# A change to a kernel

A Trainium2 kernel in Tile. Each change is traced through the code before it is run; then its result is given, and at the end why.

## The inputs

From the reference program:

~~~python
D_MODEL = 1024
BATCH = 1
SEQ = 1024
DEPTH = 2
GRID_W = 64
CTX_LEN = 256
N_MIXERS = 3
EPS = 1e-6
F32 = jnp.float32
M_EXPAND = 2
M_DI = M_EXPAND * D_MODEL
M_HEADDIM = 64
M_NH = M_DI // M_HEADDIM
M_NG = 8
M_HPG = M_NH // M_NG
M_NS = 128
M_CONV_W = 5
M_CHUNK = 128
M_CONV_CH = M_DI + 2 * M_NG * M_NS
M_IN = M_DI + M_CONV_CH + 2 * M_NH
A_HEADDIM = 64
A_NH = D_MODEL // A_HEADDIM
A_NKV = 4
A_REP = A_NH // A_NKV
A_W = A_NH * A_HEADDIM
A_KW = A_NKV * A_HEADDIM
A_IN = 2 * A_W + 2 * A_KW
A_QBLOCK = 128
ROPE_BASE = 10000.0
S_DI = D_MODEL
S_GROUP = 16
S_NG = S_DI // S_GROUP
S_P = 64
N_A = (DEPTH + N_MIXERS - 1) // N_MIXERS
N_B = (DEPTH + N_MIXERS - 2) // N_MIXERS
N_C = DEPTH // N_MIXERS
kernel_name = 'hybrid_ssd_gqa_s5_diffusion_trunk'
~~~

The reference program's inputs, by name, type and shape:

~~~text
x: float32 [1, 1024, 1024]
c: float32 [1, 1024]
ctx: float32 [1, 256, 1024]
c_ctx: float32 [1024]
norm_w: float32 [2, 1024]
mod_w: float32 [2, 1024, 3072]
mod_b: float32 [2, 3072]
final_norm_w: float32 [1024]
m_in_w: float32 [1, 1024, 6208]
m_conv_w: float32 [1, 5, 4096]
m_conv_b: float32 [1, 4096]
m_a_log: float32 [1, 2, 32]
m_dt_bias: float32 [1, 2, 32]
m_d: float32 [1, 32]
m_norm_w: float32 [1, 2048]
m_out_w: float32 [1, 2048, 1024]
a_in_w: float32 [1, 1024, 2560]
a_q_norm: float32 [1, 64]
a_k_norm: float32 [1, 64]
a_out_w: float32 [1, 1024, 1024]
s_in_w: float32 [0, 1024, 2048]
s_lambda_re: float32 [0, 2, 64, 64]
s_lambda_im: float32 [0, 2, 64, 64]
s_log_step: float32 [0, 2, 64]
s_b_re: float32 [0, 2, 64, 64, 16]
s_b_im: float32 [0, 2, 64, 64, 16]
s_c_re: float32 [0, 2, 64, 16, 64]
s_c_im: float32 [0, 2, 64, 16, 64]
s_d: float32 [0, 1024]
s_glu_w: float32 [0, 1024, 1024]
s_glu_b: float32 [0, 1024]
s_out_w: float32 [0, 1024, 1024]
~~~

## The kernel

This version passes the check below. Parts that the changes do not touch are left out, as marked.

~~~python
import heapq
from contextlib import ExitStack
from types import SimpleNamespace
import concourse.bass as bass
import concourse.tile as tile
from concourse import mybir
FT = mybir.dt.float32
FR = mybir.dt.float32r
I32 = mybir.dt.int32
AF = mybir.ActivationFunctionType
OP = mybir.AluOpType
AX = mybir.AxisListType
PSUM = bass.MemoryType.PSUM
DRAM = bass.MemoryType.DRAM
D = 1024
NT = 10
TOK = 128 * NT
KT = D // 128
EPS = 1e-6
NEVER = -1e30
NG = 8
UW = TOK + 6
CW = TOK + 2
BLOCKS = ((0, 2), (2, 6), (6, 10))
NBLK = ((0, 256), (256, 768), (768, 1280))
SUM_POOL = (0, 1, 2, 3, 5, 6, 8)
WE = 4
SC_ACT, LO_POOL = (1, 4, 7), (0, 3, 6)
ORDER = [("c", 0, q) for q in range(4)] + [("z", 0, 0)]
for g_ in range(1, 8):
    ORDER += [("c", g_, 0), ("c", g_, 1), ("z", 0, 0)] + [("z", 0, 0)] * (g_ in (2, 4, 6)) + [("c", g_, 2), ("c", g_, 3)]
ORDER += [("z", 0, 0)] * 5
NCH, NLAB = 6, 3
URGENT, LATE, DT_RANK = 30., 40., 15.
SWITCH = {"ACT": (8., 1.28), "PE": (15., .2)}
# ... lines 36 to 44 stand in the diff
        self.free, self.ops, self.turns, self.given = dict(rings), [], {}, {}
    def hold(self, ring):
        self.turns[ring] = self.turns.get(ring, 0) + 1
        return SimpleNamespace(ring=ring, users=0, n=self.turns[ring])
    def count(self, ring):
        return self.turns[ring] - 1
    def turn(self, name):
        self.turns[name] = self.turns.get(name, 0) + 1
        return self.turns[name] % 2
    def op(self, eng, f, after=(), rank=0., us=.38, takes=(), uses=(), table=None, move=MOVE, small=False):
        takes = [(h, sum(x.ring == h.ring for x in takes[:i])) for i, h in enumerate(takes)]
        holds = list({id(h): h for h in (*(h for h, _ in takes), *uses)}.values())
        o = SimpleNamespace(eng=eng, f=f, after=[a for a in after if a], rank=rank, us=us, takes=takes, holds=holds,
                            table=table, end=None, n=len(self.ops), move=.05 if small else move)
        for h in holds:
            h.users += 1
        self.ops.append(o)
        return o
    def order(self):
        todo = {}
        for o in self.ops:
            todo.setdefault(o.eng, []).append(o)
        for q in todo.values():
            q.sort(key=lambda o: (o.rank, o.n))
        busy, table, moved, now, started, events = {e: 0. for e in todo}, {}, 0., 0., [], [0.]
        ends = []
        while any(todo.values()):
# ... lines 72 to 77 left out
            for e, q in todo.items():
                if busy[e] > now + 1e-9:
                    continue
                best = None
                for o in q:
                    if best and o.rank > best[0]:
                        break
                    if any(a.end is None or a.end + (0. if a.eng == e else LINK) > now + 1e-9 for a in o.after):
                        continue
                    if any(self.free[h.ring] <= i or h.ring not in ANY and h.n != self.given.get(h.ring, 0) + i + 1
                           for h, i in o.takes):
                        continue
                    r = o.rank + (SWITCH[e][0] if o.table and o.table != table.get(e) else 0.)
                    if best is None or r < best[0]:
                        best = (r, o)
                if not best:
                    continue
                o = best[1]
                q.remove(o)
                for h, _ in o.takes:
# ... lines 98 to 100 left out
                if o.table and o.table != table.get(e):
                    table[e], us = o.table, us + SWITCH[e][1]
                busy[e] = now + us
                o.end = busy[e]
                if e == "SP":
                    moved = max(moved, o.end) + o.move
                    o.end = moved + LAND
                started.append(o)
# ... lines 109 to 114 left out
def rows(ap, parts):
# ... lines 116 to 118 left out
def emit(tc, A, out):
    nc = tc.nc
    V, S, G, T, Q = nc.vector, nc.scalar, nc.gpsimd, nc.tensor, nc.sync
# ... lines 122 to 124 left out
    BIG = right.enter_context(tc.tile_pool(name="big", bufs=1, side="right"))
# ... lines 126 to 135 left out
    def mm3(o, lh, ll, rh, rl, first, last):
        T.matmul(o, lh, rh, start=first, stop=False)
        T.matmul(o, lh, rl, start=False, stop=False)
        T.matmul(o, ll, rh, start=False, stop=last)
    class Ring:
# ... lines 141 to 144 left out
        def split(self, w):
            hi = self.pool.tile([128, 512], FR, tag="whi", bufs=self.parts, name="whi")
            lo = self.pool.tile([128, 512], FR, tag="wlo", bufs=self.parts, name="wlo")
            S.activation(hi, w, AF.Copy)
# ... lines 149 to 163 left out
    normw = P0.tile([128, 2, KT], FT, name="normw")
    cc = P0.tile([128, KT, 2], FT, name="cc")
# ... lines 166 to 168 left out
    gcol = [P0.tile([128, KT, 2], FT, name=f"gcol{i}") for i in range(2)]
    shcol = [P0.tile([128, KT, 2], FT, name=f"shcol{i}") for i in range(2)]
# ... lines 171 to 179 left out
    def mod_cols(i, shift, scale):
        V.tensor_copy(shcol[i], shift)
        V.scalar_tensor_tensor(gcol[i], scale, 1.0, normw[:, i, :, None].to_broadcast([128, KT, 2]),
                               op0=OP.add, op1=OP.mult)
    def both_parts():
        return [BIG.tile([128, KT, TOK], FR, tag=n, name=n) for n in ("inh", "inl")]
# ... lines 186 to 189 left out
    def psum(tag, shape):
        return PS.tile(shape, FT, tag=tag, bufs=PSN[tag], name=tag)
# ... lines 192 to 206 left out
    plan = Plan({"piece": 20, "xt": 4, "raw": 4, "wraw": 2, "mraw": 2, "wparts": 4, "pj": 2, "ub": 2, "ch": NCH, "zs": 2, "tc": 2,
                 "st": 1, "yd": 1, "yo": 1, "xst": 1, "Bt": 1, "PV": 1, "xw": 3, "tm": 1, "lab": NLAB, "W0": 2, "W1": 2, "es": 3})
    pool, begun = {}, []
    def change(name, **kw):
        def swap():
# ... lines 212 to 214 left out
            begun.append(st)
            pool["now"] = st.enter_context(tc.tile_pool(name=name, bufs=1, **kw))
        return swap
    first = [plan.op("-", change("su"), us=0.)]
    X = {}
    def small(rank, dst, src):
        return plan.op("SP", lambda: Q.dma_start(dst, src), [], rank, small=True)
    def sums():
        hold = [plan.hold(n) for n in ("st", "yo", "yd")]
        t, last = {}, None
        bias = P0.tile([128, 2, 16], FT, name="modbc")
        b = small(-990, bias, A["mod_bc"])
        for i in range(32):
            ch, kt = divmod(i, KT)
            hp = plan.hold("piece")
            def bring(i=i, ch=ch, kt=kt):
                if i == 0:
                    X["spare"] = BIG.tile([128, KT * TOK], FT, tag="inh", name="spare")
                w = X["spare"][:, (i % 20) * 512:(i % 20 + 1) * 512]
                Q.dma_start(w, A["mod_w"][0, kt * 128:(kt + 1) * 128, ch * 512:(ch + 1) * 512])
            def product(i=i, ch=ch, kt=kt):
                if i == 0:
                    t["p"] = [psum(n, [128, 4, 2]) for n in ("st", "yo", "yd", "yd")]
                w = X["spare"][:, (i % 20) * 512:(i % 20 + 1) * 512]
                for c in range(4):
                    T.matmul(t["p"][c][:, ch], w[:, c * 128:(c + 1) * 128], cc[:, kt], start=(kt == 0), stop=(kt == KT - 1))
            a = plan.op("SP", bring, first, -900 + i, takes=[hp])
            last = plan.op("PE", product, [a, last], -900 + i, .9, takes=hold if i == 0 else [], uses=hold + [hp])
        def columns():
# ... lines 244 to 248 left out
            mod_cols(0, m[:, 0:KT], m[:, KT:])
            X["inh"], X["inl"] = both_parts()
        return plan.op("DVE", columns, [last, b], -900, 2.2, uses=hold)
    def normalised(t, rank):
        hold, x = plan.hold("ch" if t < NCH else "xt"), {}
# ... lines 254 to 261 left out
        def mean():
            x["r"] = pool["now"].tile([128, 1], FT, tag="rs", bufs=4, name="rsq")
            V.tensor_scalar(x["r"], x["s"], 1.0 / D, EPS, op0=OP.mult, op1=OP.add)
        a = plan.op("SP", bring, first, rank, takes=[hold], move=1.75)
# ... lines 266 to 268 left out
        a = plan.op("DVE", lambda: V.tensor_scalar(x["t"], x["t"], x["r"], None, op0=OP.mult), [a], rank, 1.0, uses=[hold])
        return x, hold, a
    def modulated(b, xs, cols, rank):
        lo, hi = NBLK[b]
        n, j = hi - lo, int(lo == 0)
        for kt in range(KT):
            bank, raw, t = plan.hold("tc"), plan.hold("raw"), {}
            def turn(kt=kt, t=t):
                t["p"] = psum("tc", [128, 512])
# ... lines 278 to 285 left out
            def high(kt=kt, t=t):
                S.activation(X["inh"][:, kt, lo:hi], t["x"], AF.Copy)
            def low(kt=kt, t=t):
                (G if kt in LO_POOL else V).tensor_tensor(X["inl"][:, kt, lo:hi], t["x"], X["inh"][:, kt, lo:hi].bitcast(FT),
                                                          op=OP.subtract)
            w = n > 256
            a = plan.op("PE", turn, [x[2] for x in xs], rank, .11 * len(xs), takes=[bank], uses=[bank] + [x[1] for x in xs])
# ... lines 293 to 303 left out
    rest = [small(-850 + i, *p) for i, p in enumerate(
        [(convw, A["conv_w"]), (convb, A["conv_b"]), (dtbias, A["dt_bias"]), (a_bc, rows(A["a_log"], 128)), (mnw, A["m_norm_w"])] +
# ... lines 306 to 317 left out
    def step_sizes():
        raw, parts = plan.hold("wraw"), [plan.hold("wparts") for _ in range(2)]
# ... lines 320 to 325 left out
        def high(i):
            t[i] = BIG.tile([128, 4, 2, 64], FR, tag="whi", bufs=4, name="wd")
            S.activation(t[i][:, :, 0], halves(i), AF.Copy)
        def low(i):
            V.tensor_tensor(t[i][:, :, 1], halves(i), t[i][:, :, 0].bitcast(FT), op=OP.subtract)
        a = plan.op("SP", bring, [], DT_RANK - 40, takes=[raw])
        ws = []
        for i in range(2):
            b = plan.op("ACT", lambda i=i: high(i), [a], DT_RANK, .41, takes=[parts[i]], uses=[raw])
            ws.append(plan.op("DVE", lambda i=i: low(i), [b], DT_RANK, .42, uses=[raw, parts[i]]))
        done = []
        for b, (lo, hi) in enumerate(NBLK):
            bank, p, last = plan.hold("pj"), {}, None
            w5 = hi - lo > 256
            for kt in range(KT):
                def product(kt=kt, p=p, lo=lo, hi=hi):
                    if not kt:
                        p["p"] = psum("pj", [128, 512])[:, :hi - lo]
                    w, o = t[kt // 4][:, kt % 4], p["p"]
                    if kt:
                        T.matmul(o[0:64], w[:, 0], X["inl"][:, kt, lo:hi], start=False, stop=False)
                    T.matmul(o, w.rearrange("p a b -> p (a b)"), X["inh"][:, kt, lo:hi], start=(kt == 0), stop=(kt == KT - 1))
                    if not kt:
                        T.matmul(o[0:64], w[:, 0], X["inl"][:, kt, lo:hi], start=False, stop=False)
                last = plan.op("PE", product, [last, ws[kt // 4], ready_in[b, kt]], DT_RANK, .47 if w5 else .43,
# ... lines 351 to 357 left out
            a = step("ACT", bias, [last, rest[2]], .68 if w5 else .47, uses=[bank])
            done.append(step("DVE", both, [a], .68 if w5 else .41, uses=[bank]))
        return done
    def decays(a):
        cs = []
        for c0, c1 in ((0, 8), (8, 10)):
            bank, t = plan.hold("tc"), {}
            def turn(c0=c0, c1=c1, t=t):
                t["p"] = psum("tc", [128, 8, 2, 32])
# ... lines 367 to 372 left out
            b = step("PE", turn, a, .08 * (c1 - c0), takes=[bank])
            cs.append(step("DVE", keep, [b], .7 if c1 - c0 > 4 else .3, uses=[bank]))
        aa = step("ACT", lambda: S.activation(a_bc, a_bc, AF.Exp), [rest[3]], .26, table="exp")
# ... lines 376 to 380 left out
        e = [step("ACT", lambda: S.activation(Y["ex"], Y["ex"], AF.Exp), e, .74, table="exp")]
# ... lines 382 to 386 left out
        for k in range(7, 0, -1):
            fs.append((lambda k=k: V.scalar_tensor_tensor(Y["pp"], Y["pp"], 1.0 / (2 * k + 1), Y["zz"], op0=OP.add, op1=OP.mult), .82))
# ... lines 389 to 393 left out
        for d in range(2):
# ... lines 395 to 400 left out
            dAs.append(step("DVE", rate, dt + [aa] + dAs, .48))
# ... lines 402 to 406 left out
        ln = step("ACT", lambda: S.activation(Y["lnd"], Y["lnd"], AF.Ln), ln, .74, table="ln")
        las = []
        for d, name in ((0, "triu"), (1, "tril")):
            bank, t = plan.hold("tc"), {}
            def cum(d=d, name=name, t=t):
                t["p"] = psum("tc", [128, NT, 32])
# ... lines 413 to 417 left out
            b = step("PE", cum, [dAs[d], tr], .55, takes=[bank])
# ... lines 419 to 436 left out
        a = step("DVE", lambda: V.tensor_tensor(te_t, te_t, Y["lnd"], op=OP.add), te + [ln], .82)
        te = step("ACT", lambda: S.activation(te_t, te_t, AF.Exp), [a], .76, table="exp")
        u = step("DVE", lambda: V.tensor_tensor(u_t, Y["lnd"], Y["la"], op=OP.subtract), las + [ln], .82)
        lac = step("DVE", lambda: V.tensor_copy(tab("lac", [128, NT, 2, 32]).rearrange("p c d h -> p d c h"), Y["la"]), las, .5)
        ls, es = [], []
        for c0, c1 in ((0, 4), (4, 8), (8, 10)):
            bank, t = plan.hold("tc"), {}
            def turn(c0=c0, c1=c1, t=t):
# ... lines 445 to 463 left out
    def load(src, after=(), rank=0., raws="wraw"):
# ... lines 465 to 470 left out
            t["hi"] = BIG.tile([128, 512], FR, tag="whi", bufs=4, name="whi")
            t["lo"] = BIG.tile([128, 512], FR, tag="wlo", bufs=4, name="wlo")
            S.activation(t["hi"], t["w"], AF.Copy)
        def low():
            (G if odd else V).tensor_tensor(t["lo"], t["w"], t["hi"].bitcast(FT), op=OP.subtract)
# ... lines 476 to 480 left out
    def project(ct, rank):
        w = [load(A["w_in"][ct, :, h * 512:(h + 1) * 512], rank=rank + .1 * h) for h in range(2)]
        for b, (lo, hi) in enumerate(NBLK):
            bank, t, last = plan.hold("pj"), {}, None
            def product(kt, t=t, lo=lo, hi=hi):
                if kt == 0:
                    t["p"] = psum("pj", [128, 512])[:, :hi - lo]
                k = slice((kt % 4) * 128, (kt % 4 + 1) * 128)
                ws = w[kt // 4][0]
                mm3(t["p"], ws["hi"][:, k], ws["lo"][:, k], X["inh"][:, kt, lo:hi], X["inl"][:, kt, lo:hi], kt == 0,
                    kt == KT - 1)
            for kt in range(KT):
                last = plan.op("PE", lambda kt=kt, f=product: f(kt), [last, w[kt // 4][2], ready_in[b, kt]], rank + .01 * b,
# ... lines 494 to 498 left out
        for lo, hi, pt, bank, mm in project(16 + ct, rank):
# ... lines 500 to 515 left out
    def z_tile(zt, rank):
        for lo, hi, pt, bank, mm in project(zt, rank):
            hold, t = plan.hold("zs"), {}
            def gate(lo=lo, hi=hi, pt=pt, t=t):
# ... lines 520 to 523 left out
    def mix(g, chs, rank):
# ... lines 525 to 528 left out
        def op(eng, f, after, us, **kw):
            seq[0] += .01
            return plan.op(eng, f, after, rank + seq[0], us, **kw)
# ... lines 532 to 535 left out
        def trans(n, c):
            t0, bank, t = tok0(c), plan.hold("tc"), {}
            def turn():
# ... lines 539 to 555 left out
        def state(i):
            bank, t, mms = plan.hold("st"), {}, []
            for d, c in ((0, i), (1, BORD[i])):
# ... lines 559 to 562 left out
                def product(d=d, c=c):
                    if d == 0:
                        t["st"] = psum("st", [128, 2, 4, 64])
                    T.matmul(flat(t["st"][:, d]), s["Bt"][:, c, :], flat(t[d]), start=True, stop=True)
# ... lines 567 to 580 left out
                pv[0] = op("DVE", lambda: V.tensor_tensor(s["PV"][:, i], t["tm"], t["st"], op=OP.add), [a] + mms, .68,
                           uses=[ht, hPV, bank])
# ... lines 583 to 608 left out
            a = op("DVE", lambda: V.tensor_tensor(t["w", 0], t["w", 0], t["w", 1], op=OP.add), [w[1] for w in ws], .75,
                   uses=[w[0] for w in ws])
            a = op("DVE", lambda: V.tensor_tensor(t["w", 0], t["w", 0], t["cb"][:, None, :].to_broadcast([128, 4, 128]),
                                                  op=OP.mult), [a, b], .68, uses=[ws[0][0], bank])
# ... lines 613 to 639 left out
        def y_out(bi, q):
# ... lines 641 to 644 left out
            for d in range(2):
# ... lines 646 to 655 left out
                def outer(d=d, cs=cs):
                    t["y"] = psum("yo", [128, 512])
# ... lines 658 to 662 left out
                e = op("SP", bring, third + [e_op], .8, takes=[he])
                a = op("PE", outer, [pv[0], ac], .23 * len(cs), takes=[hy], uses=[hPV, hc])
                a = op("DVE", weigh, [a, e], .68 if n > 256 else .28, uses=[he, hy])
                last = g == NG - 1 and bi == 2
                eng, E, us = ("DVE", V, .75) if last else ("POOL", G, 1.5)
# ... lines 668 to 675 left out
                if bi == 0 or d == 1:
                    def store(d=d, lo=lo, hi=hi):
                        (S if last else Q).dma_start(y_d[2 * g + q, :, k0 + lo:k0 + hi], t["e", d][:, lo:hi])
                    op("SP", store, [a], .38, uses=[he])
# ... lines 680 to 698 left out
    def mod_later(n, q, rank):
        i, ch = LATER[n]
        both = range(1 + (n < 6))
        for kt in (2 * q, 2 * q + 1):
# ... lines 703 to 711 left out
            a = plan.op("SP", bring, third, rank - 20, takes=[raw])
# ... lines 713 to 720 left out
        b = plan.op("SP", bias, third, rank, takes=[hr], small=True)
        last = []
        for j in both:
# ... lines 724 to 727 left out
            def high(j=j, w=w):
                w["hi"] = BIG.tile([128, 512], FR, tag="whi", bufs=4, name="whi")
                w["lo"] = BIG.tile([128, 512], FR, tag="wlo", bufs=4, name="wlo")
                S.activation(w["hi"], macc[j], AF.Copy)
            def low(j=j, w=w):
                V.tensor_tensor(w["lo"], macc[j], w["hi"].bitcast(FT), op=OP.subtract)
            def total(w=w):
                w["p"] = psum("tc", [128, 512])
                T.matmul(w["p"], onesr, w["hi"], start=True, stop=False)
                T.matmul(w["p"], onesr, w["lo"], start=False, stop=True)
            def keep(k=k, w=w):
                S.activation(t["r"][k:k + 1], w["p"][k:k + 1], AF.Copy)
# ... lines 740 to 744 left out
            last.append(a)
            a = plan.op("PE", total, [a], rank, .47, takes=[bank], uses=[hp])
            a = plan.op("ACT", keep, [a], rank, .59, uses=[bank, hr])
            plan.op("SP", store, [a], rank, uses=[hr])
        done[0] = last[-1]
    chs, rank, zts = {}, 0., iter(range(16))
    for kind, g, q in ORDER:
        rank += 10
        if kind == "z":
            z_tile(next(zts), rank)
            continue
        chs.setdefault(g, []).append(conv_tile((2 * g, 2 * g + 1, 16 + g, 24 + g)[q], rank))
# ... lines 757 to 767 left out
    M2 = p2.enter_context(tc.tile_pool(name="m2", bufs=1, reuse_waits="tile"))
    work = [M2.tile([128, 5, 1024], FT, tag=n, name=f"work{n}") for n in ("kh", "kl")]
    work.append(M2.tile([128, 3, 1024], FT, tag="vv", name="workvv"))
    def psum(tag, shape):
        return PS.tile(shape, FT, tag=tag, bufs={"ob": 6, "tr": 2}[tag], name=tag)
    with ExitStack() as st:
# ... lines 774 to 780 left out
        plan = Plan({**rings, "wa": 4, "wb": 4, "wraw": 2, "ob": 6, "tr": 2, "graw": 2, "wg": 4, "sq": 2, "ss": 4, "xn": 3, "rot": 2, "xd": 4,
                     "qs": 2, "sg": 2})
        BLK2 = ((0, 4), (4, 7), (7, 10))
        Z, rows_in, cols_in = {}, [], []
        def context_rows():
            a = [plan.op("SP", lambda i=i: Q.dma_start(rt1[2 * i:2 * i + 2], m_d[:, (i + 1) * 1024:(i + 2) * 1024]), [], 125, small=True)
                 for i in range(2)]
            gs = [plan.op("SP", lambda j=j: Q.dma_start(gts[j], rows(m_d[j, 0:1024], 128)), [], 126, move=1.75) for j in range(2)]
            hold, t = plan.hold("tr"), {}
            def turn():
                t["p"] = psum("tr", [128, KT, 4])
                for kt in range(KT):
                    T.transpose(t["p"][:, kt, :], rt1[:, kt * 128:(kt + 1) * 128], ident[0:4, 0:4])
            rows_in.extend(gs)
            b = plan.op("PE", turn, a, 990, .6, takes=[hold])
            cols_in.append(plan.op("DVE", lambda: mod_cols(1, t["p"][:, :, 0:2], t["p"][:, :, 2:4]), [b], 1000, .5, uses=[hold]))
        def weights(b, kt, h, R):
# ... lines 798 to 803 left out
            def high():
                t["hi"] = own.pool.tile([128, 512], FR, tag="whi", bufs=4, name="whi")
                t["lo"] = own.pool.tile([128, 512], FR, tag="wlo", bufs=4, name="wlo")
                S.activation(t["hi"], t["w"], AF.Copy)
            def low(E):
                E.tensor_tensor(t["lo"], t["w"], t["hi"].bitcast(FT), op=OP.subtract)
            Z["w"] = a = plan.op("SP", bring, [], R - 45, takes=[raw])
# ... lines 811 to 814 left out
        def gated(b, kt, R):
# ... lines 816 to 824 left out
            def high():
                t["h"] = S2.tile([128, 512], FR, tag=f"yh{k}", bufs=1, name="yh")[:, :n]
                t["l"] = S2.tile([128, 512], FR, tag=f"yl{k}", bufs=1, name="yl")[:, :n]
                S.activation(t["h"], t["yt"], AF.Copy, scale=mnw[:, kt:kt + 1])
            def low():
                V.scalar_tensor_tensor(t["l"], t["yt"], mnw[:, kt:kt + 1], t["h"].bitcast(FT), op0=OP.mult, op1=OP.subtract)
            a = plan.op("SP", bring, [], R - 50, us=.76, takes=[hy], move=2 * MOVE)
# ... lines 832 to 834 left out
            q = Z.get(("acc", b), Z.get(("acc read", b - 2)))
            if kt == 0:
                Z["acc", b] = plan.op("ACT", lambda: S.activation(acc, t["yt"], AF.Square), [a, q], R - 20, .6, uses=[hy])
            else:
                s = plan.op("ACT", lambda: S.activation(t["zt"], t["yt"], AF.Square), [a], R - 20, .6, uses=[hy])
                Z["acc", b] = plan.op("POOL", lambda: G.tensor_tensor(acc, acc, t["zt"], op=OP.add), [s, q], R - 10, 1.47 if wide else 1.13,
                                      uses=[hy])
            return t, hh, l
        def products(b):
            b0, b1 = BLK2[b]
            banks = {(t, h): plan.hold("ob" if b1 - t < 4 else "tr") for t in range(b0, b1) for h in range(2)}
            po, last = {}, {}
            for kt in range(16):
# ... lines 848 to 850 left out
                for t in range(b0, b1):
                    def product(t=t, kt=kt, y=y, ws=ws):
                        k = slice((t - b0) * 128, (t - b0 + 1) * 128)
                        for h in range(2):
                            if not kt:
                                po[t, h] = psum("ob" if b1 - t < 4 else "tr", [128, 512])
                            w = ws[h][0]
                            mm3(po[t, h], y["h"][:, k], y["l"][:, k], w["hi"], w["lo"], kt == 0, kt == 15)
                    bs = [banks[t, h] for h in range(2)]
                    last[t] = plan.op("PE", product, [last.get(t), ly] + [w[2] for w in ws], R + t - b0, 1.38, takes=[] if kt else bs,
                                      uses=bs + [hh] + [w[1] for w in ws])
            Z["last"] = list(last.values())
            for t in range(b0, b1):
# ... lines 864 to 868 left out
                def right(t=t, h1=h1):
                    S.activation(h1[:, 512:], po[t, 1], AF.Copy)
                a = plan.op("DVE", left, [last[t]] + rows_in, R - 700, .68, takes=[hold], uses=[banks[t, 0]])
                c = plan.op("ACT", right, [last[t]], R - 700, .6, uses=[banks[t, 1], hold])
                c = plan.op("POOL", lambda h1=h1, g=g: G.tensor_tensor(h1[:, 512:], h1[:, 512:], g[:, 512:], op=OP.mult), [c] + rows_in, R - 700,
                            1.46, uses=[hold])
                Z["h1", t] = (h1, hold, [a, c])
        def turn_half(t, xt, h):
            p = psum("tr", [128, 4, 128])
# ... lines 878 to 886 left out
        def parts_of(t, h):
# ... lines 888 to 890 left out
            return (lambda: S.activation(ih, w, AF.Copy)), (lambda: V.tensor_tensor(il, w, ih.bitcast(FT), op=OP.subtract))
# ... lines 892 to 896 left out
        def closing(b):
# ... lines 898 to 900 left out
            def total():
                t["p"] = psum("tr", [128, 4])
# ... lines 903 to 909 left out
            a = Z["acc read", b] = plan.op("PE", total, [Z["acc", b]], R - 400, .5, takes=[bank])
# ... lines 911 to 913 left out
            for i in range(b0, b1):
                R = 1000 * (b + 1) + 60 * (i - b0)
                h1, hold, done = Z["h1", i]
# ... lines 917 to 925 left out
                def mean1(x=x):
                    x["r"] = M2.tile([128, 1], FT, tag="rs", bufs=3, name="rsq")
                    V.tensor_scalar(x["r"], x["s"], 1.0 / D, EPS, op0=OP.mult, op1=OP.add)
                a = plan.op("SP", bring, [], R - 60, takes=[hx], move=1.75)
                a = plan.op("DVE", plus, [a, root] + done, R, 1.74, uses=[hx, hold])
                if i >= 2:
                    Z["stored"] = plan.op("SP", lambda i=i, h1=h1: Q.dma_start(h1_d[i - 2], h1), [a], R, uses=[hold], move=1.75)
# ... lines 933 to 935 left out
                a = plan.op("ACT", lambda x=x, xt=xt, h1=h1: S.activation(xt, h1, AF.Copy, scale=x["r"]), [a], R, 1.05, uses=[hx, hold])
                for h in range(2):
                    bank, hw, p = plan.hold("tr"), plan.hold(f"w{h}"), {}
                    def turn(i=i, h=h, xt=xt, p=p):
                        p["p"] = turn_half(i, xt, h)
                    c = plan.op("PE", turn, [a], R, .44, takes=[bank, hw], uses=[hx])
# ... lines 942 to 946 left out
                    Z.setdefault(("in", i), []).append(c)
# ... lines 948 to 954 left out
        L = {}
        HEAD = 3000
# ... lines 957 to 962 left out
        opened = plan.op("-", other_pool, Z["last"], HEAD, us=0.)
# ... lines 964 to 968 left out
        cleared = plan.op("-", keys_place, [opened, Z["stored"], *(o for t in range(7, 10) for o in Z["in", t])], HEAD, us=0.)
        def norm_weights():
            for i, n in enumerate(("q_norm", "k_norm")):
                Q.dma_start(L["qkn"][:, i], rows(A[n], 128))
        a = plan.op("SP", norm_weights, [opened], HEAD, us=.76, small=True)
        b = plan.op("SP", lambda: Q.dma_start(L["rope"], A["rope"]), [opened], HEAD, move=1.75)
        scaled = plan.op("DVE", lambda: V.tensor_scalar(L["qkn"][:, 0], L["qkn"][:, 0], 0.125, None, op0=OP.mult), [a], HEAD + 10, .1)
        tabs = []
        for i in range(2):
# ... lines 978 to 984 left out
            c = [plan.op("POOL", cosines, [scaled, b, *tabs], HEAD + 20 + 40 * i, 1.1)]
            c += [plan.op("POOL", lambda x=x, y=y, f=sines: f(x, y), [scaled, b, *tabs], HEAD + 20 + 40 * i, .5) for x in range(2) for y in range(2)]
            tabs = tabs + c
        def split(ring, own, src, R, wide_low):
# ... lines 989 to 992 left out
            def high():
                t["hi"] = own().tile([128, 512], FR, tag="whi", bufs=4, name="whi")
                t["lo"] = own().tile([128, 512], FR, tag="wlo", bufs=4, name="wlo")
                S.activation(t["hi"], t["w"], AF.Copy)
            def low(E):
                E.tensor_tensor(t["lo"], t["w"], t["hi"].bitcast(FT), op=OP.subtract)
            a = plan.op("SP", bring, [opened] if ring == "wg" else [], R - 60, takes=[raw])
            a = plan.op("ACT", high, [a], R - 40, .63, takes=[parts], uses=[raw])
            a = plan.op(*(("POOL", lambda: low(G), [a], R - 30, 1.5) if wide_low else ("DVE", lambda: low(V), [a], R - 30, 1.0)), uses=[raw, parts])
            return t, parts, a
        def in_parts(t, k):
            sl = slice(t * 128, (t + 1) * 128)
            return inh[:, k, sl], inl[:, k, sl]
        def group(j, tiles, R, finish):
            banks, po, last = {t: plan.hold("ob") for t in tiles}, {}, {}
            for kt in range(KT):
                r = R + 14 * kt
                w, parts, got = split("wa", lambda: BIG, A["wqkv"][j, :, kt * 512:(kt + 1) * 512], r, kt % 2 == 1)
                for i, t in enumerate(tiles):
                    def product(t=t, kt=kt, w=w):
                        if not kt:
# ... lines 1014 to 1020 stand in the diff
        def heads(p, made, bank, t, which, R):
            x = {}
            hs, hss, hn, hd = plan.hold("sq"), plan.hold("ss"), plan.hold("xn"), plan.hold("xd")
            def tile4(tag, n):
                return L["s3"].tile([128, 4, 64], FT, tag=tag, bufs=n, name=tag)
            def square():
                x["sq"] = tile4("sq", 2)
                S.activation(flat(x["sq"]), p(), AF.Square)
            def total():
                x["ss"] = L["s3"].tile([128, 4], FT, tag="ss", bufs=4, name="ss")
                V.tensor_reduce(x["ss"], x["sq"], AX.X, OP.add)
            def mean():
                x["r"] = L["s3"].tile([128, 4], FT, tag="rh", bufs=4, name="rsq")
# ... lines 1034 to 1056 left out
                a = plan.op("DVE", lambda: V.tensor_tensor(x["xd"], x["xd"], x["rot"], op=OP.add), [a, b], R, .43, uses=[hd, hr])
            bank = plan.hold("tr")
            def across():
                x["pt"] = psum("tr", [128, 2, 128])
                for h in range(2):
                    T.transpose(x["pt"][:, h, :], flat(x["xd"][:, 2 * h:2 * h + 2]), ident)
            return x, plan.op("PE", across, [a], R, .25, takes=[bank], uses=[hd]), bank
        def put_q(j, t, x, made, bank, R):
            hold = plan.hold("qs")
            def high():
                x["qs"] = L["s3"].tile([128, 2, 2, 128], FR, tag="st", bufs=2, name="qs")
                S.activation(x["qs"][:, 0], x["pt"], AF.Copy)
# ... lines 1069 to 1074 left out
            a = plan.op("DVE", lambda: V.tensor_tensor(x["qs"][:, 1], x["pt"], x["qs"][:, 0].bitcast(FT), op=OP.subtract), [a], R, .43,
                        uses=[bank, hold])
            stored.setdefault((j, t), []).append(plan.op("SP", store, [a], R, us=1.5, uses=[hold], move=1.))
        def put_k(t, x, made, bank, R):
# ... lines 1079 to 1082 left out
            def high():
                for a in range(2):
                    S.activation(parts(0)[1][a], x["pt"][a * 64:(a + 1) * 64], AF.Copy)
# ... lines 1086 to 1094 left out
            keyed.extend([plan.op("DVE", lambda: other(0), [a], R + 5, .8), plan.op("DVE", lambda: other(1), [b], R + 5, .8)])
        stored, keyed = {}, []
        def queries_of(j):
            def finish(t, p, made, bank, R):
                for h in range(2):
                    put_q(2 * j + h, t, *heads(lambda h=h: p()[:, h * 256:(h + 1) * 256], made, bank, t, 0, R + 6 * h), R + 6 * h)
            return finish
        def keys_values(t, p, made, bank, R):
            keyed.append(plan.op("ACT", lambda: S.activation(L["vv"][:, t], p()[:, 256:512].rearrange("p (a b) -> p a b", a=4), AF.Copy),
                                 [made, cleared], R, .4, uses=[bank]))
            put_k(t, *heads(lambda: p()[:, 0:256], made, bank, t, 1, R), R)
        wgs = {}
        def gate(m, b, R):
            lo, hi = NBLK[1 + b]
            if m not in wgs:
                wgs[m] = [split("wg", lambda: L["s3"], A["wg"][m, :, h * 512:(h + 1) * 512], R + 14 * h, h == 1) for h in range(2)]
            bank, hold, t = plan.hold("ob"), plan.hold("sg"), {}
            place = plan.count("sg") % 2
            def product(q):
                if not q:
                    t["p"] = psum("ob", [128, 512])
                for kt in range(2 * q, 2 * q + 2):
                    k, w = slice((kt % 4) * 128, (kt % 4 + 1) * 128), wgs[m][kt // 4][0]
# ... lines 1118 to 1124 stand in the diff
            plan.op("SP", lambda: Q.dma_start(sg_d[m, :, lo - 256:hi - 256], L["sg"][:, place]), [a], R + 30, uses=[hold])
        qs3 = [[M2.tile([128, 512], FR, tag=f"q{u}{i}", name="q") for i in range(3)] for u in range(2)]
        first_row = M2.tile([128, 128], FR, name="first_row")
        def empty_rows(q):
            G.memset(q[2].bitcast(FT), 0.0)
        def load_queries(u, q):
            b, p = units[u]
            for i in range(2):
                Q.dma_start(q[i].bitcast(FT), q_d[i, 2 * p:2 * p + 2, :, b * 512:(b + 1) * 512].rearrange("h d t -> (h d) t"))
        HALF = [slice(h * 64, (h + 1) * 64) for h in range(2)]
        def max_tile(o, u, q, i):
            kv, half, c, kh = units[u][1] // 2, i // 5, i % 5, L["kh"]
            for qt in ((2 * half + c // 2,) if c < 4 else (2 * half, 2 * half + 1)):
                lo, hi = (c % 2 * 512, c % 2 * 512 + 512) if c < 4 else (1024, 1280)
                for h, r in enumerate(HALF):
                    T.matmul(o[h][:, (qt % 2) * 256:(qt % 2 + 1) * 256] if c == 4 else o[h],
                             q[0][r, qt * 128:(qt + 1) * 128], kh[r, kv, lo:hi], start=True, stop=True)
        def max_place(mx, i):
            half, c = i // 5, i % 5
            return mx[:, :, 2 * half + c // 2, c % 2] if c < 4 else mx[:, :, 2 * half:2 * half + 2, 2]
        nms = [M2.tile([128, 64], FT, name=f"nm{i}") for i in range(2)]
        def max_tiles(u):
            return M2.tile([128, 2, 4, 3], FT, tag="mx", bufs=2, name="mx"), \
                nms[u % 2], M2.tile([8, 128], FR, tag="mt", bufs=2, name="mt")
        def largest(nm, mx):
            V.tensor_reduce(nm[:, 0:8], mx.rearrange("p h q c -> p (h q) c"), AX.X, OP.max, negate=True)
        def shift_row(q, mt):
            for h in range(2):
                Q.dma_start(q[2][h * 64:h * 64 + 1].bitcast(FT), mt[4 * h:4 * h + 4].bitcast(FT))
        units = [(b, p) for b in range(2) for p in range(8)]
        def first_steps():
            V.tensor_scalar(first_row, ones, ident[:, 0:1], None, op0=OP.mult)
            V.tensor_scalar(first_row[64:128], ones[64:128], ident[64:128, 64:65], None, op0=OP.mult)
        def empty_tiles():
            for u in range(2):
                empty_rows(qs3[u])
            for nm in nms:
# ... lines 1162 to 1206 stand in the diff
        kh, kl, vv = L["kh"], L["kl"], L["vv"]
    p2_ps.close()
    right.close()
    right = ExitStack()
    WO = right.enter_context(tc.tile_pool(name="wo", bufs=1, side="right", reuse_waits="tile"))
    early = [WO.tile([128, WE, D], FR, name=n) for n in ("woh", "wol")]
    with ExitStack() as st:
        PS = st.enter_context(tc.tile_pool(name="ps4", bufs=1, space=PSUM, reuse_waits="tile"))
        S4 = st.enter_context(tc.tile_pool(name="s4", bufs=1, reuse_waits="tile"))
        def psum(tag, shape):
            return PS.tile(shape, FT, tag=tag, bufs={"sc": 3, "ot": 1, "dn": 1}[tag], name=tag)
        def pair():
            return psum("sc", [128, 2, 512])
        NP, NU = 6, len(units)
        plan = Plan({"q": 3, "sc": 3, "ot": 1, "dn": 1, "P": NP, "accP": 1, "accV": 1, "mx": 2, "rb": 2, "sg": 2, "ob": 2, "wr": 4})
        qs3.append([S4.tile([128, 512], FR, name=f"q2{i}") for i in range(3)])
        at = [S4.tile([128, 8, 512], FT, name=f"at{i}") for i in range(2)]
        setup = plan.op("POOL", lambda: empty_rows(qs3[2]), [], -1000, .6)
# ... lines 1225 to 1227 left out
        def pe(when, *args, **kw):
            turns.append((when, len(turns), plan.op("PE", *args, **kw)))
            return turns[-1][2]
        def queries(u):
# ... lines 1232 to 1237 left out
            brought[u] = plan.op("SP", lambda: load_queries(u, qs3[u % 3]), [setup] if u == 2 else [], 100 * u - 390, .8, takes=[held[u]],
                                 move=1.8)
        def maxima(u):
            x, q, R = qs3[u % 3], held[u], 100 * u - 130
            hm, t, rs = plan.hold("mx"), {}, []
            for i in range(10):
                hs = plan.hold("sc")
                def scores(i=i):
                    t[i] = pair()
                    max_tile([t[i][:, h] for h in range(2)], u, x, i)
                def reduce(i=i):
                    if not i:
                        t["m"] = max_tiles(u)
                    o = t[i].rearrange("p h (q k) -> p h q k", q=2) if i % 5 == 4 else t[i]
                    V.tensor_reduce(max_place(t["m"][0], i), o, AX.X, OP.max)
                a = pe(5 * u - 8 + i // 2 + (.2, .4)[i % 2], scores, [brought[u]], R, .24, takes=[hs], uses=[q], table="rows")
                rs.append(plan.op("DVE", reduce, [a], R + 10 * i - 60, 1.22, takes=[] if i else [hm], uses=[hs, hm]))
            a = plan.op("DVE", lambda: largest(t["m"][1], t["m"][0]), rs, R + 30, .25, uses=[hm])
            hs = plan.hold("dn")
            def turn():
                t["p"] = psum("dn", [128, 512])[0:64, 0:128]
                T.transpose(t["p"], t["m"][1], ident)
            a = pe(5 * u - 3 + .52, turn, [a], R, .12, takes=[hs], uses=[hm], table="cols")
            a = plan.op("ACT", lambda: S.activation(t["m"][2], t["p"][0:8], AF.Copy), [a], R - 100, .27, uses=[hm, hs])
            shifts[u] = plan.op("SP", lambda: shift_row(x, t["m"][2]), [a], R - 100, .8, uses=[hm, q], small=True)
        def unit(u):
            b, p = units[u]
            kv, R, t = p // 2, 100 * u, {}
            x, q = qs3[u % 3], held[u]
            ho, hg, ha = plan.hold("ot"), plan.hold("sg"), {e: plan.hold("acc" + e[0] if e == "POOL" else "accV") for e in ("POOL", "DVE")}
            sums = {"POOL": [], "DVE": []}
            def gate():
                t["g"] = S4.tile([128, 512], FT, tag="sg", bufs=2, name="sg")
                Q.dma_start(t["g"], sg_d[p, :, b * 512:(b + 1) * 512])
            def add_up(*tiles, e, rank):
                if len(tiles) == 1:
                    return
                E, (k0, e0, h0), (kt, e1, h1), two = G if e == "POOL" else V, tiles[0], tiles[-1], len(tiles) == 2
# ... lines 1276 to 1281 left out
            g = plan.op("SP", gate, [], R, takes=[hg])
            pv = None
            for j in range(5):
                kts = (2 * j, 2 * j + 1)
                hp = [plan.hold("P") for _ in kts]
                es = []
                for i, kt in enumerate(kts):
                    hs = plan.hold("sc")
                    def scores(kt=kt):
                        o = t["s", kt] = pair()
                        k = slice(kt * 128, (kt + 1) * 128)
                        for n in range(4):
                            for h, r in enumerate(HALF):
                                T.matmul(o[:, h], (first_row[r] if n == 3 else (kh, kl, kh)[n][r, kv, k]), x[(0, 0, 1, 2)[n]][r],
                                         start=(n == 0), stop=(n == 3))
# ... lines 1297 to 1299 left out
                    a = pe(5 * u + j + (.1, .3)[i], scores, [brought[u], shifts[u]], R, .95, takes=[hs], uses=[q], table="rows")
                    last_scores[:] = [a]
                    es.append(plan.op("ACT", expo, [a], R + 10 * kt, 1.05, takes=[hp[i]], uses=[hs]))
                def values(kts=kts):
                    if not kts[0]:
                        t["o"] = psum("ot", [128, 512])
                    for kt in kts:
                        for h in range(2):
                            T.matmul(t["o"][h * 64:(h + 1) * 64], vv[:, kt, kv], t["P", kt][:, h * 512:(h + 1) * 512],
                                     start=(kt == 0), stop=(kt == NT - 1))
                pv = pe(5 * u + j + 1.5, values, es + [pv], R, 1.72, takes=[] if j else [ho], uses=[ho] + hp, table="cols")
                for i, kt in enumerate(kts):
                    e = "POOL" if kt in SUM_POOL else "DVE"
                    sums[e].append((kt, es[i], hp[i]))
                    add_up(*sums[e], e=e, rank=R + 10 * kt + 10)
            hd, hb, he = plan.hold("dn"), plan.hold("rb"), plan.hold("ob")
            a = plan.op("DVE", lambda: V.tensor_tensor(t["DVE"], t["DVE"], t["POOL"], op=OP.add), [t["aPOOL"], t["aDVE"]], R + 110, 1.3,
                        uses=list(ha.values()))
            def out_of():
                t["b"] = S4.tile([128, 512], FT, tag="ob", bufs=2, name="ob")
                S.activation(t["b"], t["o"], AF.Copy)
            ev = plan.op("ACT", out_of, [pv], R + 60, .6, takes=[he], uses=[ho])
            def divisors():
                t["d"] = psum("dn", [128, 512])
                for h in range(2):
                    T.matmul(t["d"][h * 64:(h + 1) * 64], ones[:, 0:64], t["DVE"][:, h * 512:(h + 1) * 512], start=True, stop=True)
            def keep():
                t["r"] = S4.tile([128, 512], FT, tag="rb", bufs=2, name="rb")
                S.activation(t["r"], t["d"], AF.Copy)
            a = pe(5 * u + (6.6 if u < NU - 1 else 5.6), divisors, [a], R, .87, takes=[hd], uses=[ha["DVE"]], table="cols")
# ... lines 1330 to 1332 left out
            finished[u] = plan.op("DVE", lambda: V.tensor_tensor(at[b][:, p], t["b"], t["r"], op=OP.mult), [a, ev], R + 90, .66,
                                  uses=[hb, he])
        for u in range(NU):
            queries(u)
            if u > 1:
                maxima(u)
# ... lines 1339 to 1341 left out
        for x, y in zip(turns, turns[1:]):
            y[2].after.append(x[2])
# ... lines 1344 to 1348 left out
        for kt in range(KT):
            for h in range(2):
# ... lines 1351 to 1359 left out
                a = plan.op("SP", bring, [], R - 80 if kt < WE else 100 * NU - 150 + kt, takes=[raw])
                a = plan.op("ACT", lambda t=t, f=part: S.activation(f(0), t["w"], AF.Copy), [a] + after, R, .63, uses=[raw])
# ... lines 1362 to 1366 left out
        def table(i, src):
            def bring():
                tabs[i] = S4.tile([128, 1024], FT, tag="acc" + ("POOL", "DVE")[i], bufs=1, name="tab")
                Q.dma_start(tabs[i], rows(src, 128))
            return plan.op("SP", bring, [], 100 * NU + 200, takes=[plan.hold(("accP", "accV")[i])], move=1.75)
        in_tabs = [table(0, m_d[0, 3072:4096]), table(1, A["final_norm_w"])]
        def project_out(t):
# ... lines 1374 to 1378 left out
            def high():
                x["h"] = p_tile(FR).rearrange("p (k t) -> p k t", k=KT)
                S.activation(x["h"], src, AF.Copy)
            def low():
                x["l"] = p_tile(FR).rearrange("p (k t) -> p k t", k=KT)
# ... lines 1384 to 1387 left out
            for kt in range(KT):
                def product(kt=kt):
                    if not kt:
                        x["p"] = pair()
                    for h in range(2):
                        cc_ = slice(h * 512, (h + 1) * 512)
                        wh, wl = [(early[i][:, kt, cc_] if kt < WE else late()[i][:, kt - WE, cc_]) for i in range(2)]
                        mm3(x["p"][:, h], x["h"][:, kt], x["l"][:, kt], wh, wl, kt == 0, kt == KT - 1)
                mm = plan.op("PE", product, [mm, wparts[kt, 0], wparts[kt, 1]], R + kt, 1.38, takes=[] if kt else [hs], uses=[hs, hh, hl],
                             table="full")
            h1, ho = [plan.hold("sg") for _ in range(2)], [plan.hold("rb") for _ in range(2)]
# ... lines 1399 to 1402 left out
            b1 = plan.op("SP", bring, [], R, takes=h1, move=1.75)
            sq = []
            for h in range(2):
# ... lines 1406 to 1418 left out
                sq.append(plan.op("ACT", square, [a], R, .9, uses=[ho[h], h1[h]]))
            a = plan.op("DVE", lambda: V.tensor_tensor(x["s"][:, 0:1], x["s"][:, 0:1], x["s"][:, 1:2], op=OP.add), sq, R, .3)
            def mean():
                x["r"] = S4.tile([128, 1], FT, tag="rs", bufs=3, name="rsq")
# ... lines 1423 to 1425 left out
            for h in range(2):
                c2 = slice(h * 512, (h + 1) * 512)
                e = plan.op("DVE", lambda h=h, c2=c2: V.scalar_tensor_tensor(x["o", h], x["o", h], x["r"], tabs[1][:, c2], op0=OP.mult,
                                                                            op1=OP.mult), [a, in_tabs[1]], R, .66, uses=[ho[h]])
                plan.op("SP", lambda h=h, c2=c2: Q.dma_start(out[t * 128:(t + 1) * 128, c2], x["o", h]), [e], R, uses=[ho[h]])
# ... lines 1431 to 1473 left out
def kernel(**inputs):
# ... lines 1475 to 1479 left out
    for name, a in layout(inputs).items():
        arrays["in_" + name] = a
        A[name] = nc.dram_tensor("in_" + name, a.shape, mybir.dt.from_np(a.dtype), kind="ExternalInput").ap()
    out = nc.dram_tensor("out", (1024, D), FT, kind="ExternalOutput").ap()
# ... lines 1484 to 1487 left out
~~~

## The check

Each version is built for the chip and then run in the instruction-level simulator with its race detector on. The run must end, and the outputs must be finite and agree with the reference within bounds. A version can fail by a data race, a semaphore race, a deadlock, NaN or inf, wrong values, a read of memory that it has not written, or a refusal by the build. The simulator fills memory that was never written with NaN and refuses most reads of bytes that still belong to an earlier tile. Tile gives a tile its slot at its first write; tiles of one tag take their slots in the order in which the code first writes them, while other ready work may be reordered; a deadlock over slots is found when the kernel is built.

## Change 1, to the kernel above

~~~diff
--- before.py
+++ after.py
@@ -36,9 +36,9 @@
 LINK, MOVE, LAND = .5, .9, 2.6
 ANY = ("tc", "wparts", "pj", "sc", "dn", "tr", "ob", "sq", "ss", "xn", "rot", "xd")
 BORD = (1, 0, 9, 8, 7, 6, 5, 4, 3, 2)
-ORDER3 = [("q", 0, range(2, 6)), ("gate",), ("q", 0, range(6, 10)), ("gate",), ("kv", 2, range(0, 4)), ("gate",), ("kv", 2, range(4, 7)), ("gate",),
-          ("kv", 2, range(7, 10)), ("gate",), ("maxima", 0), ("gate",), ("gate",), ("gate",), ("q", 1, range(2, 6)),
-          ("gate",), ("maxima", 1), ("gate",), ("gate",), ("gate",), ("q", 1, range(6, 10))] + [("gate",)] * 4
+ORDER3 = [(("q", 0), range(2, 6)), "gate", (("q", 0), range(6, 10)), "gate", (("kv", 2), range(0, 4)), "gate", (("kv", 2), range(4, 7)), "gate",
+          (("kv", 2), range(7, 10)), "gate", "gate", (0, 0), "gate", (0, 2), "gate", (0, 4), (("q", 1), range(2, 6)), "gate",
+          (0, 6), "gate", (0, 8), "gate", (1, 0), "gate", (1, 2), (("q", 1), range(6, 10)), "gate", (1, 4), "gate", (1, 6), "gate", (1, 8), "gate"]
 STEP_B = {c: i for i, c in enumerate(BORD)}
 class Plan:
     def __init__(self, rings):
@@ -1014,7 +1014,7 @@
                             po[t] = psum("ob", [128, 512])
                         xh, xl = in_parts(t, kt)
                         mm3(po[t], xh, xl, w["hi"], w["lo"], kt == 0, kt == KT - 1)
-                    last[t] = plan.op("PE", product, [last.get(t), got, *Z["in", t]], r + 3 * i, .69, takes=[] if kt else [banks[t]],
+                    last[t] = plan.op("PE", product, [last.get(t), got, *Z["in", t], *then], r + 3 * i, .69, takes=[] if kt else [banks[t]],
                                       uses=[banks[t], parts])
             for i, t in enumerate(tiles):
                 finish(t, lambda t=t: po[t], last[t], banks[t], R + 14 * KT + 12 * i)
@@ -1118,7 +1118,7 @@
                     mm3(t["p"], w["hi"][:, k], w["lo"][:, k], inh[:, kt, lo:hi], inl[:, kt, lo:hi], kt == 0, kt == KT - 1)
             a = None
             for q in range(4):
-                a = plan.op("PE", lambda q=q: product(q), [a, wgs[m][q // 2][2]] + [o for x in range(lo // 128, hi // 128) for o in Z["in", x] if not q],
+                a = plan.op("PE", lambda q=q: product(q), [a, wgs[m][q // 2][2]] + [o for x in range(lo // 128, hi // 128) for o in Z["in", x] if not q] + then,
                             R + 7 * q, 1.38, takes=[] if q else [bank], uses=[bank, wgs[m][q // 2][1]])
             a = plan.op("ACT", lambda: S.activation(L["sg"][:, place], t["p"], AF.Silu), [a, cleared], R + 30, .6, takes=[hold], uses=[bank],
                         table="silu")
@@ -1162,45 +1162,50 @@
                 G.memset(nm, 0.0)
         plan.op("DVE", first_steps, [], HEAD + 300, .9)
         emptied = plan.op("POOL", empty_tiles, [], HEAD + 300, 1.3)
-        def first_maxima(u, R):
-            hold, t, rs = None, {}, []
-            came = plan.op("SP", lambda: load_queries(u, qs3[u]), [emptied, *(o for x in range(2, 6) for o in stored[0, x])], R - 60, .8, move=1.8)
-            for i in range(0, 10, 2):
-                banks = [plan.hold("ob") for _ in range(4)]
-                def scores(i=i):
-                    if not i:
-                        t["m"] = max_tiles(u)
-                    for n in range(2):
-                        t[i + n] = [psum("ob", [128, 512]) for h in range(2)]
-                        max_tile(t[i + n], u, qs3[u], i + n)
-                def reduce(i, h):
-                    o, m = t[i][h], max_place(t["m"][0], i)
-                    V.tensor_reduce(m[:, h:h + 1] if i % 5 < 4 else m[:, h], o.rearrange("p (q k) -> p q k", q=2) if i % 5 == 4 else o,
-                                    AX.X, OP.max)
-                a = plan.op("PE", scores, [came, *keyed], R + 10 * i, .5, takes=banks, uses=banks, table="rows")
+        maxed, then = [dict(rs=[]) for _ in range(2)], []
+        def first_maxima(u, i, R):
+            t = maxed[u]
+            banks = [plan.hold("ob") for _ in range(4)]
+            def scores():
+                if not i:
+                    t["m"] = max_tiles(u)
                 for n in range(2):
-                    for h in range(2):
-                        rs.append(plan.op("DVE", lambda i=i + n, h=h, f=reduce: f(i, h), [a], R + 10 * i, .68, uses=[banks[2 * n + h]]))
-            a = plan.op("DVE", lambda: largest(t["m"][1], t["m"][0]), [*rs, emptied], R + 110, .2)
+                    t[i + n] = [psum("ob", [128, 512]) for h in range(2)]
+                    max_tile(t[i + n], u, qs3[u], i + n)
+            def reduce(i, h):
+                o, m = t[i][h], max_place(t["m"][0], i)
+                V.tensor_reduce(m[:, h:h + 1] if i % 5 < 4 else m[:, h], o.rearrange("p (q k) -> p q k", q=2) if i % 5 == 4 else o, AX.X, OP.max)
+            if not i:
+                t["came"] = plan.op("SP", lambda: load_queries(u, qs3[u]), [emptied, *(o for x in range(2, 6) for o in stored[0, x])], HEAD + 400, .8,
+                                    move=1.8)
+            a = plan.op("PE", scores, [t["came"], *keyed], R, .7, takes=banks, uses=banks)
+            then[:] = [a]
+            t["rs"] += [plan.op("DVE", lambda n=n, h=h: reduce(i + n, h), [a], R, .68, uses=[banks[2 * n + h]]) for n in range(2) for h in range(2)]
+            if i < 8:
+                return
+            a = plan.op("DVE", lambda: largest(t["m"][1], t["m"][0]), [*t["rs"], emptied], R, .2)
             bank = plan.hold("tr")
             def turn():
                 t["p"] = psum("tr", [64, 128])
                 T.transpose(t["p"], t["m"][1], ident)
-            a = plan.op("PE", turn, [a], R + 110, .15, takes=[bank])
-            a = plan.op("ACT", lambda: S.activation(t["m"][2], t["p"][0:8], AF.Copy), [a], R + 110, .27, uses=[bank])
-            plan.op("SP", lambda: shift_row(qs3[u], t["m"][2]), [a], R + 110, .8, small=True)
+            a = plan.op("PE", turn, [a], R, .15, takes=[bank])
+            a = plan.op("ACT", lambda: S.activation(t["m"][2], t["p"][0:8], AF.Copy), [a], R, .27, uses=[bank])
+            plan.op("SP", lambda: shift_row(qs3[u], t["m"][2]), [a], R, .8, small=True)
         turns = [(m, b) for m in range(8) for b in range(2)]
         turns[:4] = [(0, 0), (1, 0), (0, 1), (1, 1)]
         R = HEAD
         for what in ORDER3:
-            if what[0] == "gate":
+            if what == "gate":
                 gate(*turns.pop(0), R)
                 R += 28
-            elif what[0] == "maxima":
-                first_maxima(what[1], R)
+            elif isinstance(what[0], int):
+                first_maxima(*what, R)
+                continue
             else:
-                group(what[1], what[2], R, keys_values if what[1] == 2 else queries_of(what[1]))
-                R += 14 * KT * len(what[2]) // 4
+                (kind, j), tiles = what
+                group(j, tiles, R, keys_values if kind == "kv" else queries_of(j))
+                R += 14 * KT * len(tiles) // 4
+            then[:] = []
         with tc.manual_schedule():
             for f in plan.order():
                 f()
~~~

### Trace

1. Hunks in order.
   - ORDER3: entries become `"gate"` strings, `((kind, j), range)` groups and `(u, i)` maxima steps. It touches the order of the "ob" PSUM banks and the rings "sg", "wg", "wa" and "qs".
   - `group`: every product gains `*then` as a predecessor.
   - `gate`: every one of the four product steps gains `+ then`.
   - `first_maxima`: split into one call per pair of score tiles, with state in `maxed[u]`. It touches four "ob" banks per call, one "tr" bank at the end, tags "mx" and "mt", `nms[u]` and `qs3[u]`. `table="rows"` disappears.
   - The loop: new dispatch, a `continue` after maxima, and `then[:] = []` otherwise.

2. Are there 16 gates for 16 entries of `turns`? The first line of the list has 4. The second has two after kv 7-10, one after (0,0), one after (0,2) and one after the q1 group on tiles 2-5, so 9 in all. The third has one each after (0,6), (0,8), (1,0), the last q group, (1,4), (1,6) and (1,8), which makes 16. `turns.pop(0)` never runs dry and every sg_d stripe is written.

3. Does the dispatch read each entry correctly? `"gate"` is matched first. `(0, 0)` has an int first and goes to `first_maxima(*what, R)` with u=0, i=0. `(("q", 0), range(2, 6))` has a tuple first and falls to `(kind, j), tiles = what`. Groups are q0 on 2-9, kv on 0-9 and q1 on 2-9, the same sets as before. Maxima calls are i = 0, 2, 4, 6, 8 for u = 0 and u = 1: complete.

4. Is `then` bound when it is used? `group` and `gate` are closures over the enclosing function's name, and the printed calls sit in the ORDER3 loop, after `maxed, then = ...`. The lists `[..., *then]` and `[...] + then` are built when `plan.op` is called, so later clearing does not change them; `op` also copies `after`. After (0,4) the q1 group on tiles 2-5 gets that score op, then `then` is emptied, so the following gate has none.

5. Shared state across calls. `t = maxed[u]` is a fresh dict per u from the comprehension. `i` is a parameter, so `scores` and `reduce` of each call see their own value. Trip u=0, i=0: `t["m"]` is set in `scores`, `t[0]`, `t[1]` hold two banks each; four DVE ops call `reduce(0, h)` and `reduce(1, h)`. Trip i=4: tile 4 has c=4, so `m[:, h]` and the `(q k)` view apply; tile 5 starts half 1. Trip i=8: tiles 8 and 9, then the tail runs with 20 reduces in `t["rs"]`. All 24 columns of mx are written: per h, 4 qt by 3 c.

6. Could a score step for i=2 be emitted before i=0, so that `t["m"]` is absent in `reduce`? All five share `t["came"]` and `keyed`, both complete together for every one of them. Rank R never decreases from call to call, and n grows. The planner scans in (rank, n) order and a later step needs the same four banks, so whenever i=2 is startable i=0 is too and is taken first. With no `table`, no switch cost perturbs that choice. Closed by `if best is None or r < best[0]`.

7. Are the bytes read by the scores written first? `came` waits on `emptied` and on `stored[0, x]` for x in 2-5, all created by the first q group. Units 0 and 1 are (0,0) and (0,1), heads 0-3, tokens of block 0; `queries_of(0)` with h=0 stores that first 256-column head block. `*keyed` is evaluated after all three kv groups were created, so it holds all keys. `came` at rank HEAD+400 can start no sooner than those predecessors end.

8. And the tail: `largest` waits for all reduces and `emptied`, which zeroes nm; `turn` waits for it; the ACT copy and `shift_row` follow, and `shift_row` comes after the memset of q[2]. "mx" and "mt" have bufs=2 and two units use them, so interleaving u=1 early never lacks a slot.

9. Can banks lock up? "ob" has 6, a score step takes 4 at once. "sg" is not in ANY, so Silu ops go in creation order, and a finished gate keeps its bank until its turn. Number the gates: 7=(3,0) after (0,0), 8=(3,1) after (0,2), 9=(4,0) free of `then`, 10=(4,1) after (0,6), 11=(5,0) after (0,8), 12=(5,1) after (1,0), 13=(6,0) free.
   Ring "wg" has 4 slots, two m at a time, in turn order. While gate 7 waits for scores, m=4 may be loaded once m=2 is done, so only gate 9 (and not 13) can sit ahead: one bank held, 5 free.

10. The worse case is 11 and 12 finished while 10 waits for (0,6): two banks held, 4 free, exactly enough. Gate 9 would be a third, but then its own turn has come, as m=5 needs gates 7 and 8 finished, and it drains. The q1 group's banks drain through `heads`, which does not depend on "sg". The second q1 group cannot run ahead of the first, since "wa" and "qs" are ordered rings and its weights wait for the first's products. Four free banks are always reached, so no cycle appears.

11. PSUM hazards. Scores use row halves 0-63 and 64-127. The PSUM page warns that two row tiles must not write one bank at once; here `t[i + n]` has one bank per h, so each bank sees one row tile. For c=4 both matmuls of a bank belong to the same half, with disjoint columns and no accumulation, so clearing `has_written` loses nothing. A gate or group that reuses such a bank is a new tile, and its slot comes free only after the DVE reduces that read the scores, which themselves wait for the matmuls.

12. Operands are as before: VectorE reduces one PSUM input into SBUF, and the ACT copy reads PSUM partitions 0-7. Dropping `table="rows"` changes only the planner's cost estimate. No tile grows in size, so space is unchanged.

13. Weighing. No fault was found in counts, closures, readiness or banks. The riskiest new access is the four-bank score step amid gates that hold banks for an ordered Silu; it is closed by the "wg" ring order together with each gate's own `then`. Left-out planner lines keep a small doubt about stalls. The forecast is a pass.

Verdict before the run: it passes the check (chance of passing: 88 in 100).

### Result

The version passed the check.

## Why change 1 passed

A near version produced NaN or inf:

~~~text
NonfiniteError: sg_d_69 has 65536 nan elements, 100%
~~~

From that version to this one:

~~~diff
--- before.py
+++ after.py
@@ -38,6 +38,6 @@
 BORD = (1, 0, 9, 8, 7, 6, 5, 4, 3, 2)
 ORDER3 = [(("q", 0), range(2, 6)), "gate", (("q", 0), range(6, 10)), "gate", (("kv", 2), range(0, 4)), "gate", (("kv", 2), range(4, 7)), "gate",
-          (("kv", 2), range(7, 10)), "gate", (0, 0), "gate", (0, 2), "gate", (0, 4), "gate", (0, 6), (("q", 1), range(2, 6)),
-          (0, 8), "gate", (1, 0), "gate", (1, 2), "gate", (1, 4), (("q", 1), range(6, 10)), (1, 6), "gate", (1, 8), "gate", "gate", "gate"]
+          (("kv", 2), range(7, 10)), "gate", "gate", (0, 0), "gate", (0, 2), "gate", (0, 4), (("q", 1), range(2, 6)), "gate",
+          (0, 6), "gate", (0, 8), "gate", (1, 0), "gate", (1, 2), (("q", 1), range(6, 10)), "gate", (1, 4), "gate", (1, 6), "gate", (1, 8), "gate"]
 STEP_B = {c: i for i, c in enumerate(BORD)}
 class Plan:
~~~

The easiest thing to break was the number of `"gate"` entries. Each pops one of 16 pairs at `gate(*turns.pop(0), R)`, and nothing checks that `turns` ends empty. Here the three lines of `ORDER3` hold 4, 5 and 7 gates, so all 16 are planned. Each one stores its half row with `Q.dma_start(sg_d[m, :, lo - 256:hi - 256], ...)`.

The near version's lines hold 4, 4 and 7, that is 15. The pair left over is the last, (7, 1), so `sg_d[7, :, 512:1024]` is never written. `unit` reads `sg_d[p, :, b * 512:(b + 1) * 512]`, which for p = 7, b = 1 is exactly that block. It has 128 × 512 = 65536 elements, the message's count. The 100% then most likely refers to the block read, since the message does not give the slice. The simulator fills unwritten memory with NaN.

The rule comes from the code: every stripe that `unit` reads needs its gate turn. The old list in the diff also had 16 gates: 4, 4, then 4 plus `[("gate",)] * 4`.

On a chip. No chip run of this version is shown, and a pass in the simulator leaves that open.

The trace in hindsight. The forecast was right. Step 2 decided it: it counted 16 gates and tied them to every `sg_d` stripe. Step 10 is false in "The worse case is 11 and 12 finished while 10 waits for (0,6)". Gates 11 and 12 carry `+ then`, holding the scores (0,8) and (1,0), which by step 6's rank order start after (0,6), so neither can have finished by then. Step 13 ranked bank holding as the riskiest place, but the near version failed on the gate count instead. The pass settles the doubt over planner stalls for this build. Step 13's doubt rested on left-out planner lines.

To carry over. When a hand-written schedule list that pops work from another list is rearranged, count its entries against that list, and match each popped item to the later read of what it stores.
